# A change to a kernel

A Trainium2 kernel in raw Bass. Each change is traced through the code before it is run; then its result is given, and at the end why.

## The inputs

From the reference program:

~~~python
D_MODEL = 2048
BATCH = 1
SEQ = 256
DEPTH = 1
CHUNK = 64
SB_HEADS = 8
SB_HEAD_DIM = 128
SB_WIDTH = SB_HEADS * SB_HEAD_DIM
SB_QBLOCK = 128
HG_HEADS = 8
HG_KEY_DIM = 128
HG_VAL_DIM = 128
HG_WIDTH = HG_HEADS * HG_KEY_DIM
HG_VWIDTH = HG_HEADS * HG_VAL_DIM
RMS_EPS = 1e-6
PEER_HEADS = 8
PEER_HALF = 128
PEER_QDIM = 2 * PEER_HALF
N_KEYS = 128
N_EXPERTS = N_KEYS * N_KEYS
PEER_TOPK = 16
PEER_TOKBLOCK = 128
DEEPNORM_ALPHA = (2.0 * DEPTH) ** 0.25
DEEPNORM_BETA = (8.0 * DEPTH) ** -0.25
LN_EPS = 1e-5
IN_SIZES = (SB_WIDTH, SB_WIDTH, SB_WIDTH,
            HG_WIDTH, HG_WIDTH, HG_VWIDTH, HG_VWIDTH,
            D_MODEL, D_MODEL)
IN_OFFSETS = tuple(int(v) for v in np.cumsum(IN_SIZES)[:-1])
D_IN = int(sum(IN_SIZES))
kernel_name = "hybrid_sb_hgrn2_peer_deepnorm_block"
_drawn_inputs = setup_inputs
def setup_inputs(seed: int = 0) -> dict:
    key = jax.random.key(seed)
    ks = jax.random.split(key, 20)
    def nrm(k, shape, scale):
        return jax.random.normal(k, shape, jnp.float32) * scale
    L = DEPTH
    return {
        "x": nrm(ks[0], (BATCH, SEQ, D_MODEL), 1.0),
        "c": nrm(ks[1], (BATCH, D_MODEL), 1.0),
        "w_ada": nrm(ks[2], (L, D_MODEL, 6 * D_MODEL), 0.5 * D_MODEL ** -0.5),
        "b_ada": nrm(ks[3], (L, 6 * D_MODEL), 0.01),
        "w_in": nrm(ks[4], (L, D_MODEL, D_IN), D_MODEL ** -0.5),
        "hg_lb_logits": nrm(ks[5], (DEPTH + 1, HG_WIDTH), 0.1),
        "hg_norm_g": 1.0 + nrm(ks[6], (L, HG_VWIDTH), 0.02),
        "w_branch_a": nrm(ks[7], (L, SB_WIDTH, D_MODEL), SB_WIDTH ** -0.5),
        "w_branch_b": nrm(ks[8], (L, HG_VWIDTH, D_MODEL), HG_VWIDTH ** -0.5),
        "w_out": nrm(ks[9], (L, D_MODEL, D_MODEL), DEEPNORM_BETA * D_MODEL ** -0.5),
        "ln1_g": 1.0 + nrm(ks[10], (L, D_MODEL), 0.02),
        "ln1_b": nrm(ks[11], (L, D_MODEL), 0.02),
        "peer_wq": nrm(ks[12], (L, D_MODEL, PEER_HEADS * PEER_QDIM), D_MODEL ** -0.5),
        "peer_subkeys": nrm(ks[13], (L, PEER_HEADS, 2, N_KEYS, PEER_HALF), PEER_HALF ** -0.5),
        "peer_u": nrm(ks[14], (L, N_EXPERTS, D_MODEL), D_MODEL ** -0.5),
        "peer_v": nrm(ks[15], (L, N_EXPERTS, D_MODEL), DEEPNORM_BETA),
        "ln2_g": 1.0 + nrm(ks[16], (L, D_MODEL), 0.02),
        "ln2_b": nrm(ks[17], (L, D_MODEL), 0.02),
    }
def setup_inputs(seed=0):
    import zlib
    import numpy as np
    out = dict(_drawn_inputs(seed))
    spreads = {}
    factors = {'hg_norm_g': 3.181, 'ln2_g': 2.899, 'ln2_b': 2.826}
    for name, (base, spread) in spreads.items():
        noise = np.random.default_rng([zlib.crc32(name.encode()), seed]).standard_normal(out[name].shape)
        drawn = base * np.exp(spread * noise) if base else spread * noise
        out[name] = __import__('jax').numpy.asarray(drawn.astype(out[name].dtype))
    for name, factor in factors.items():
        out[name] = (out[name] * factor).astype(out[name].dtype)
    return out
~~~

## The kernel

This version passes the check below. Parts that the changes do not touch are left out, as marked.

~~~python
import itertools
import math
from contextlib import ExitStack, contextmanager
import numpy as np
import concourse.bass as bass
from concourse import mybir
F32 = mybir.dt.float32
U32 = mybir.dt.uint32
ALU = mybir.AluOpType
ACT = mybir.ActivationFunctionType
AX_X = mybir.AxisListType.X
ds = bass.ds
P = 128
TOKENS = 256
BLOCKS = TOKENS // P
D_MODEL = 2048
KT = D_MODEL // P
HEADS = 8
HEAD_DIM = 128
COLS = 256
PAIRS = HEADS * HEAD_DIM // COLS
CHUNK = KT * COLS
# ... lines 23 to 25 left out
TOPK = 16
SLOTS = HEADS * TOPK
N_KEYS = 128
# ... lines 29 to 35 left out
QUADS = 4
GROUP = P // QUADS
QCOLS = D_MODEL // QUADS
# ... lines 39 to 41 left out
Z_SCALE = 1.0 / math.sqrt(HEAD_DIM)
LOWEST = -3.0e38
EARLY_PAIRS = 3
# ... lines 45 to 53 stand in the diff
GATE0 = HGRN0 + 4 * PAIRS
GATES = D_MODEL // COLS
OUT0 = GATE0 + 3 * GATES
QUERY0 = OUT0 + D_MODEL // COLS
N_CHUNKS = QUERY0 + D_MODEL // COLS
C_IDENT = 0
C_ONES = C_IDENT + P
C_LATER = C_ONES + P
# ... lines 62 to 74 left out
    before = c[:, C_BEFORE:C_LEVELS].reshape(P, 3, P)
# ... lines 76 to 88 left out
class Steps:
    def __init__(self, engine, sem):
        self.engine, self.sem, self.base, self.n = engine, sem, 0, 0
    def step(self, instruction):
        instruction.then_inc(self.sem, 1)
        self.n += 1
    def settle(self):
        self.engine.wait_ge(*self.reached())
    def reached(self):
        return self.sem, self.base + self.n
    def link(self, instruction):
        self.step(instruction)
        self.settle()
    @contextmanager
    def loop(self, count, steps):
        before = self.base + self.n
# ... lines 105 to 109 left out
def block_kernel(nc, consts, x_rows, x_t, cond_cols, ada_early, ada_late, bias_cols, bias_late, w_early, weights, lb_logits, norm_gain,
                 ln_cols, ln_rows, subkeys_t, expert_u, expert_v, dense_u, x_mid, mod2, out):
    with ExitStack() as ctx:
        def sb(name, shape, dt=F32):
            return ctx.enter_context(nc.sbuf_tensor(name, shape, dt))
        def sem(name):
            return ctx.enter_context(nc.semaphore(name))
# ... lines 117 to 120 left out
        arena = sb("arena", [P, 7 * CHUNK])
        ring = [arena[:, s * CHUNK:(s + 1) * CHUNK].rearrange("p (k n) -> p k n", k=KT) for s in range(4)]
# ... lines 123 to 126 left out
        h2_t = arena[:, 6 * CHUNK:7 * CHUNK].rearrange("p (k t) -> p k t", k=KT)
# ... lines 128 to 130 left out
        xr = buf_a[:].rearrange("p (b n) -> p b n", b=BLOCKS)
# ... lines 132 to 135 left out
        h2 = buf_b[:].rearrange("p (b n) -> p b n", b=BLOCKS)
# ... lines 137 to 139 left out
        gate1, shift2, scale2 = (mod_rows[:, n * D_MODEL:(n + 1) * D_MODEL] for n in range(3))
        gate2q = mod_rows[:, 3 * D_MODEL:3 * D_MODEL + QCOLS]
        row = D_MODEL
        u_slot = [arena[:, s * row:(s + 1) * row] for s in (4, 5, 6, 7)] + [shift2]
# ... lines 144 to 152 left out
        ident, ones = cst[:, C_IDENT:C_ONES], cst[:, C_ONES:C_LATER]
        later = cst[:, C_LATER:C_BEFORE]
        before = cst[:, C_BEFORE:C_LEVELS]
# ... lines 156 to 169 left out
        gain2_col, bias2_col = cols[:, 194:210], cols[:, 210:226]
# ... lines 171 to 210 left out
        sk = part(2048).rearrange("p (c n) -> p c n", c=2 * HEADS)
        pq_t = [part(512) for _ in range(2)]
# ... lines 213 to 224 left out
        pos = sb("pos", [P, TOPK], U32)
        hilo = sb("hilo", [P, 2, TOPK], U32)
# ... lines 227 to 233 stand in the diff
        gates_q = part(BLOCKS * SLOTS).rearrange("p (b s) -> p b s", b=BLOCKS)
# ... lines 235 to 241 stand in the diff
        s_bias = sem("late_bias_loaded")
        loaded = [sem(f"slot{s}_loaded") for s in range(4)]
        used = [sem1(f"slot{s}_used") for s in range(4)]
# ... lines 245 to 259 left out
        s_on, s_tr, s_bt = sem("o_normed"), sem("o_transposed"), sem1("hgrn_ready")
        s_ea, s_eb, s_a, s_am, s_bm = sem1("ga_exp"), sem1("gb_exp"), sem("branch_a"), sem1("a_merged"), sem1("b_merged")
# ... lines 262 to 274 stand in the diff
        dense_used = [sem1(f"dense{s}_used") for s in range(2)]
        s_dact, s_tok, s_slot = sem("dense_act_ready"), sem("choice_transposed"), sem("choice_by_slot")
# ... lines 277 to 285 left out
        def wait_alone(engine, sem, value):
            engine.wait_ge(sem, value)
            engine.nop(nofuse=True)
        def wait_for_row(engine, row):
            engine.wait_ge(u_used[row % U_RING], 2 + row // U_RING)
        F_ATTN = (4, 4, 4, 4)
        F_HGRN = tuple(n + m * 2 for n, m in zip(F_ATTN, (1, 1, 1, 0)))
        F_GATE = tuple(n + PAIRS for n in F_HGRN)
        F_OUT = tuple(n + m * GATES for n, m in zip(F_GATE, (1, 1, 1, 0)))
        F_QUERY = tuple(n + 2 for n in F_OUT)
        F_END = tuple(n + m * 4 for n, m in zip(F_QUERY, (1, 1, 0, 0)))
# ... lines 297 to 303 stand in the diff
        def shares(steps, count):
            return {step: range(i * count // len(steps), (i + 1) * count // len(steps)) for i, step in enumerate(steps)}
        BEFORE_MASKS = 20
        DENSE_U_AT = shares(dense_steps[0], 4 * BEFORE_MASKS)
        for step, pieces in shares(dense_steps[1], 4 * (DENSE - BEFORE_MASKS)).items():
            DENSE_U_AT[step] = [4 * BEFORE_MASKS + i for i in pieces]
        DENSE_V_AT = shares(v_steps, 4 * DENSE)
        TOKENS_AT = shares(mask_steps, TOKENS)
        SOFT_AT = {choice_steps[4 * k - 2]: k for k in range(4, BLOCKS * HEADS)}
        BATCHES_OF_HEADS = [(0, 0, 1), (0, 1, 4), (0, 4, HEADS), (1, 0, HEADS)]
# ... lines 314 to 317 left out
        for step, pieces in DENSE_U_AT.items():
# ... lines 319 to 323 left out
        for step in row_order[:row_order.index((HEADS, TOPK - 1)) + 1]:
            if step in mask_steps and mask_steps.index(step) >= MIX_DELAY and mask_steps.index(step) % 4 == MIX_DELAY % 4:
                WEIGH_AT[step] = mixed
                DONE_TILES[mixed] = done
                mixed += 1
            for a in GELU_AT.get(step, ()):
                MIXED_AT.setdefault(step, []).append(a)
                DONE_TOKENS[a] = mixed * BATCH
# ... lines 332 to 337 stand in the diff
            sp.dma_start(cols[:, 128:160], bias_cols).then_inc(s_cols, 16)
            sp.dma_start(logits, lb_logits).then_inc(s_cols, 16)
            sp.dma_start(norm_col, norm_gain).then_inc(s_cols, 16)
            sp.dma_start(cols[:, 162:194], ln_cols).then_inc(s_cols, 16)
            for g in range(EARLY_STEPS):
                for a in range(2):
                    n = 2 * g + a
                    s = n % 4
                    sp.wait_ge(used[s], 1 + n // 4)
                    sp.dma_start(arena[:, s * CHUNK:(s + 1) * CHUNK], ada_early[n * P:(n + 1) * P, :]).then_inc(loaded[s], 16)
                sp.wait_ge(early_used[g % 2], 1 + g // 2)
                sp.dma_start(early_slot[g % 2].rearrange("p k n -> p (k n)"), w_early[g * P:(g + 1) * P, :])\
                    .then_inc(early_loaded[g % 2], 16)
                if g == 0:
                    sp.dma_start(buf_a[:], x_t).then_inc(s_x, 16)
            sp.dma_start(cst[:], consts).then_inc(s_const, 16)
            def stream(turns, first, slots, filled):
                with sp.Fori(0, turns) as i:
                    for s in slots:
                        sp.wait_ge(used[s], i + (1 + filled[s]))
                        sp.dma_start(arena[:, s * CHUNK:(s + 1) * CHUNK],
                                     weights[ds((i * len(slots) + first + s) * P, P), :]).then_inc(loaded[s], 16)
            stream(2, ATTN0, range(3), F_ATTN)
            stream(PAIRS, HGRN0, range(4), F_HGRN)
            stream(GATES, GATE0, range(3), F_GATE)
            sp.wait_ge(used[1], 1 + F_OUT[1])
            sp.dma_start(xr, x_rows).then_inc(s_xr, 16)
            stream(2, OUT0, range(4), F_OUT)
            sp.wait_ge(s_mg, 1 + GATES)
            sp.dma_start(sk, subkeys_t).then_inc(s_sk, 16)
            sp.wait_ge(s_row, 1 + 12)
# ... lines 369 to 375 stand in the diff
                sp.wait_ge(dense_used[a % 2], 1 + a // 2)
                sp.dma_start(dense_slot[a % 2], dense_u[a * P:(a + 1) * P, :]).then_inc(dense_loaded[a % 2], 16)
            def load_v_tile(a):
                t = DENSE + a
                sp.wait_ge(dense_used[t % 2], 1 + t // 2)
# ... lines 381 to 387 stand in the diff
                sp.dma_start(ln2q[j * GROUP:(j + 1) * GROUP], ln_rows[2:4, j * QCOLS:(j + 1) * QCOLS].partition_broadcast(GROUP))\
                    .then_inc(s_ln[1], 16)
            for a in range(2, DENSE):
                load_v_tile(a)
            for a in range(BLOCKS * QUADS):
                sp.wait_ge(s_fin, a + 1)
                for j in range(QUADS):
                    sp.dma_start(out[a * GROUP:(a + 1) * GROUP, j * QCOLS:(j + 1) * QCOLS],
                                 xo[j * GROUP:(j + 1) * GROUP, a // QUADS, a % QUADS]).then_inc(s_out, 16)
            sp.wait_ge(s_out, 16 * BLOCKS * QUADS * QUADS)
        @block.gpsimd
        def _(pool):
# ... lines 400 to 407 left out
            for g in range(2):
                with pool.Fori(0, KT // 2) as i:
                    for s in range(2):
                        pool.wait_ge(ada_used[s], i + (1 + g * KT // 2))
                        pool.dma_start(ada_slot[s], ada_late[ds((i * 2 + s) * P, P), g * ADA_COLS:(g + 1) * ADA_COLS])\
                            .then_inc(ada_loaded[s], 16)
            for s in range(2):
                pool.wait_ge(ada_used[s], 1 + KT)
            pool.dma_start(ln1, ln_rows[0:2, :].partition_broadcast(P)).then_inc(s_ln[0], 16)
            def gather_row(table, indices, n, e, slots, row_used, row_loaded):
                row = n * TOPK + e
                ring = len(slots)
                wait_alone(pool, row_used[row % ring], 1 + row // ring)
                column = n % HEADS * TOPK + e
                pool.indirect_dma_start(slots[row % ring], None, table,
                                        bass.IndirectOffsetOnAxis(ap=indices[:, n // HEADS, column:column + 1], axis=0),
                                        bounds_check=GATHERED - 1, oob_is_err=False)\
                    .then_inc(row_loaded[row % ring], 16)
            def gather_u(n, e):
# ... lines 427 to 444 stand in the diff
            for n in range(1, BLOCKS * HEADS):
                wait_alone(pool, s_ex, n + 1)
                for e in range(TOPK):
                    gather_u(n, e)
                    if e == 0 and n in (2, 5, HEADS + 1):
                        wait_alone(pool, s_exq, (2, 5, HEADS + 1).index(n) + 2)
# ... lines 451 to 457 left out
        def _(act_e):
# ... lines 459 to 461 left out
            run(cond_sig, cond_in, ACT.Exp, scale=-1.0).then_inc(s_sig, 1)
# ... lines 463 to 466 left out
            for g in range(EARLY_STEPS):
# ... lines 468 to 472 left out
                for k in range(2 * g, 2 * g + 2):
                    run(h_t[:, k], h_t[:, k], ACT.Identity, bias=shift1[:, k:k + 1], scale=scale1[:, k:k + 1]).then_inc(s_h, 1)
            def q_copy(pair, bank):
                run(qk_t[:, pair, 0], ps[:, bank, :].rearrange("p (h t) -> p h t", h=2), ACT.Copy, scale=Z_SCALE).then_inc(s_q, 1)
            def v_copy(pair):
                act_e.wait_ge(used[V_SLOTS[pair]], 1 + F_ATTN[V_SLOTS[pair]] + V_TURNS[pair] + 1)
                run(v_rows, ps[:, V_BANKS[pair], :].rearrange("p (b n) -> p b n", b=2), ACT.Copy).then_inc(s_v, 1)
# ... lines 480 to 483 left out
            for pair in range(PAIRS):
# ... lines 485 to 487 left out
                run(a_log, a_exp, ACT.Ln, bias=1.0).then_inc(s_log, 1)
# ... lines 489 to 492 left out
                if pair == EARLY_PAIRS - 1:
                    act_e.wait_ge(used[0], 1 + F_ATTN[0] + 2)
# ... lines 495 to 497 left out
            with me.loop(PAIRS, 5) as i:
                act_e.wait_ge(used[0], i + (1 + F_HGRN[0] + 1))
                act_e.wait_ge(s_bt, 1 + i)
                run(f_gate, ps[:, 0, :], ACT.Exp, scale=-1.0).then_inc(s_ef, 1)
                act_e.wait_ge(s_f, i * 2 + 2)
                run(f_log, f_gate, ACT.Ln).then_inc(s_lf, 1)
                act_e.wait_ge(used[1], i + (1 + F_HGRN[1] + 1))
                run(hq_t, ps[:, 1, :], ACT.Copy).then_inc(s_hq, 1)
# ... lines 506 to 508 left out
                act_e.wait_ge(used[2], i + (1 + F_HGRN[2] + 1))
                run(hv_rows, ps[:, 2, :].rearrange("p (b n) -> p b n", b=2), ACT.Copy).then_inc(s_hv, 1)
                act_e.wait_ge(s_cr, i + 1)
                run(cross_t, ps[:, 2, 0:256].rearrange("p (h t) -> p h t", h=2), ACT.Copy).then_inc(s_crr, 1)
# ... lines 513 to 518 left out
                run(rstd, rstd, ACT.Exp, scale=-0.5).then_inc(s_rs, 1)
                act_e.wait_ge(used[3], i + (1 + F_HGRN[3] + 1))
                run(g_exp, ps[:, 7, :], ACT.Exp, scale=-1.0).then_inc(s_eg, 1)
            with me.loop(GATES, 0) as i:
                act_e.wait_ge(used[0], i + (1 + F_GATE[0] + 1))
                act_e.wait_ge(s_am, 1 + i)
                run(ga_exp, ps[:, 0, :], ACT.Exp, scale=-1.0).then_inc(s_ea, 1)
                act_e.wait_ge(used[1], i + (1 + F_GATE[1] + 1))
                act_e.wait_ge(s_bm, 1 + i)
                run(gb_exp, ps[:, 1, :], ACT.Exp, scale=-1.0).then_inc(s_eb, 1)
            for n in range(12):
                act_e.wait_ge(s_mm, n + 1)
                run(mod_rows[:, n * 512:(n + 1) * 512], ps[:, 5 + n % 2, :], ACT.Copy).then_inc(s_row, 1)
            act_e.wait_ge(s_mm, 13)
            run(gate2q, ps[:, 5, :], ACT.Identity, bias=1.0).then_inc(s_row, 1)
            nc.scalar.preload_act_table_set("natural_log_exp_and_others")
            for b in range(BLOCKS):
                act_e.wait_ge(s_var, b + 1)
                me.link(run(ln_log[b], ln_mv[b][:, 1:2], ACT.Ln))
                run(ln_rstd[b], ln_log[b], ACT.Exp, scale=-0.5).then_inc(s_std, 1)
            act_e.wait_ge(s_std, BLOCKS)
            me.link(run(ln_log[1], ln_mv[1][:, 0:1], ACT.Copy, scale=-1.0))
# ... lines 541 to 552 stand in the diff
                run(own, own, ACT.Exp).then_inc(s_se, 1)
            def gelu(n):
                wait_for_row(act_e, (n + 1) * TOPK - 1)
                if n:
                    act_e.wait_ge(s_wgt, n)
                to_quads(lambda k, g: gel_q[k * GROUP:(k + 1) * GROUP, g * QUADS:(g + 1) * QUADS],
                         lambda k, g: act[n % 2][g * GROUP:(g + 1) * GROUP, k * QUADS:(k + 1) * QUADS], ACT.Gelu).then_inc(s_gel, 1)
            def to_quads(target, source, function):
# ... lines 561 to 566 left out
            def batch_to_quads(target, source, i):
                b, first, end = BATCHES_OF_HEADS[i]
# ... lines 569 to 572 left out
            def experts_to_quads(i):
                b, _, end = BATCHES_OF_HEADS[i]
                act_e.wait_ge(s_ex, b * HEADS + end)
                batch_to_quads(expert_q, expert, i).then_inc(s_exq, 1)
            def gates_to_quads(i):
                b, _, end = BATCHES_OF_HEADS[i]
                act_e.wait_ge(s_gl, b * HEADS + end)
                batch_to_quads(gates_q, gates_left, i).then_inc(s_gq, 1)
            def rstd_of_groups(turn, first, last):
                act_e.wait_ge(s_moment, turn + 1)
                me.link(run(q_log[:, first:last], q_mv[:, first:last, 1], ACT.Ln, bias=ln_eps))
                run(q_rstd[:, first:last], q_log[:, first:last], ACT.Exp, scale=-0.5).then_inc(s_std, 1)
# ... lines 585 to 599 left out
            def choice_by_slot(b):
# ... lines 601 to 606 left out
                run(minus_gate_t[:, t], ps[:, 6, 2 * P:3 * P], ACT.Copy, scale=-1.0).then_inc(s_slot, 1)
            def mask_cols(t):
# ... lines 609 to 611 left out
                me.link(run(distance[t // 2 % 2], keys, ACT.Abs, bias=minus_col_t[:, t:t + 1]))
                run(col_mask[:, t % MASKS], distance[t // 2 % 2], ACT.Relu, bias=gate_t[:, t:t + 1], scale=minus_gate_t[:, t:t + 1])\
                    .then_inc(s_col, 1)
            def keep(h, b, halves):
                s = h % 2
# ... lines 617 to 634 stand in the diff
                    act_e.wait_ge(used[s], 1 + F_QUERY[s] + h // 2 + 1)
# ... lines 636 to 643 stand in the diff
                if h == 0:
                    soft_exp(0)
                if h == 1:
                    experts_to_quads(0)
                if h == 3:
# ... lines 649 to 654 stand in the diff
                    soft_exp(3)
            for n in range(1, BLOCKS * HEADS):
# ... lines 657 to 682 left out
        def _(pe):
            mm = nc.tensor.matmul
# ... lines 685 to 697 left out
            for g in range(EARLY_STEPS):
                pe.wait_ge(used[(2 * g + 1) % 4], 2 + (2 * g + 1) // 4)
# ... lines 700 to 703 left out
                for k in range(2):
                    pe.wait_ge(s_h, 2 * g + k + 1)
                    for c in range(EARLY_TILES):
                        first, end = g == 0 and k == 0, g == EARLY_STEPS - 1 and k == 1
# ... lines 708 to 771 left out
            with pe.Fori(0, PAIRS) as i:
# ... lines 773 to 806 left out
                project_t(7, 3, h_t, halves=[1]).then_inc(used[3], 1)
# ... lines 808 to 812 left out
            with pe.Fori(0, GATES) as i:
                pe.wait_ge(loaded[0], i * 16 + (F_GATE[0] + 1) * 16)
                pe.wait_ge(s_ea, 1 + i)
                project_t(0, 0, h_t).then_inc(used[0], 1)
                pe.wait_ge(loaded[1], i * 16 + (F_GATE[1] + 1) * 16)
                pe.wait_ge(s_eb, 1 + i)
                project_t(1, 1, h_t).then_inc(used[1], 1)
                pe.wait_ge(loaded[2], i * 16 + (F_GATE[2] + 1) * 16)
# ... lines 821 to 823 left out
                project_t(3, 2, hgrn_t, BRANCH_KT, BRANCH_KT).then_inc(used[2], 1)
            def spread_mod_rows(which):
                for n in which:
                    if n > 1:
                        pe.wait_ge(s_row, n)
# ... lines 829 to 834 left out
                    mm(ps[:, 5 + n % 2, :], ones, mod_rows[:, n * 512:(n + 1) * 512], start=True, stop=True).then_inc(s_mm, 1)
            for s in range(2):
                pe.wait_ge(ada_used[s], 1 + KT)
            spread_mod_rows(range(4))
            pe.wait_ge(s_mg, 1 + GATES)
            for i in range(2):
                for s in range(4):
                    pe.wait_ge(loaded[s], (F_OUT[s] + i + 1) * 16)
                    if i:
                        pe.wait_ge(s_y, 2 + s)
                    project_rows(s, s, merged_t).then_inc(used[s], 1)
                    if (i, s) == (1, 0):
                        pe.wait_ge(s_modl, 16)
# ... lines 848 to 869 stand in the diff
                pe.wait_ge(v_loaded[row % V_RING], 16 * (row // V_RING + 1))
                for j in range(QUADS):
                    last = mm(ps[j * GROUP:(j + 1) * GROUP, n // HEADS * QUADS + g, :], spread_w[n % 2][:, e, :],
                              v_slot[row % V_RING][:, j * QCOLS:(j + 1) * QCOLS],
                              start=n % HEADS == 0 and e % QUADS == 0, stop=False, skip_group_check=True)
                last.then_inc(v_used[row % V_RING], 1)
            def turn_stats(turn, groups):
                pe.wait_ge(s_stat, turn + 1)
# ... lines 878 to 904 left out
            def transpose_choice(b):
# ... lines 906 to 909 left out
                nc.tensor.transpose(ps[:, 6, 2 * P:3 * P], gates[:, b, :], ident).then_inc(s_tok, 1)
            def spread_gates(t):
# ... lines 912 to 920 left out
                mm(ps[:, 6 + i % 2, t % BATCH * DENSE:(t % BATCH + 1) * DENSE], col_mask[:, t % MASKS], row_mask[i % 2][:, t % BATCH, :],
                   start=True, stop=True, skip_group_check=True).then_inc(s_gmm, 1)
            def score_half(h, c):
                s = h % 2
                for b in range(BLOCKS):
# ... lines 926 to 960 stand in the diff
                if n == FIRST_MASKS:
                    pe.wait_ge(s_gt, BLOCKS * HEADS)
# ... lines 963 to 981 left out
        def _(dve):
# ... lines 983 to 999 left out
            v.tensor_scalar(scale1_bias, scale1_bias, 1.0, None, ALU.add).then_inc(s_modc, 1)
            for g in range(EARLY_STEPS):
# ... lines 1002 to 1004 left out
                for a in range(2):
# ... lines 1006 to 1009 left out
                    for r in range(KT // 2):
# ... lines 1011 to 1013 left out
                        else:
                            row = v.scalar_tensor_tensor(out=total, in0=tile[:, r], scalar=factor, in1=total, op0=ALU.mult, op1=ALU.add)
# ... lines 1016 to 1048 left out
            with me.loop(PAIRS, 9) as i:
# ... lines 1050 to 1063 left out
                for h in range(2):
                    end = cum[:, h, 0, P - 1:P]
                    v.tensor_scalar(far[:, h, 0], cum[:, h, 0], -1.0, end, ALU.mult, ALU.add)
                    v.tensor_copy(far[:, h, 1], cum[:, h, 1])
                for n in range(LEVELS):
# ... lines 1069 to 1071 left out
                    end = c[:, :, 0, half - 1:half].to_broadcast([P, 256 // half, half])
# ... lines 1073 to 1116 left out
            with me.loop(GATES, 4) as i:
# ... lines 1118 to 1128 left out
                dve.wait_ge(used[2], i + (1 + F_GATE[2] + 1))
# ... lines 1130 to 1132 left out
                v.tensor_tensor(merged_t[:, ds(i * 2, 2), :], m_a.rearrange("p (h t) -> p h t", h=2),
                                m_b.rearrange("p (h t) -> p h t", h=2), ALU.add).then_inc(s_mg, 1)
            def gain_and_bias():
# ... lines 1136 to 1139 left out
                v.tensor_tensor(bias2_col, shifts, bias2_col, ALU.add).then_inc(s_colp, 1)
            dve.wait_ge(s_xr, 16)
            dve.wait_ge(s_row, 1 + 4)
            y = out_term
            for i in range(2):
                for s in range(4):
                    dve.wait_ge(used[s], i + (1 + F_OUT[s] + 1))
# ... lines 1147 to 1156 left out
                    if s % 2:
                        dve.wait_ge(s_y, i * 4 + (2 + s))
                        for b in range(BLOCKS):
                            me.step(v.bn_stats(ln_stats[b][:, i * 2 + s // 2:i * 2 + s // 2 + 1].rearrange("p a c -> p (a c)"),
                                               xr[:, b, (i * 4 + (s - 1)) * COLS:(i * 4 + (s + 1)) * COLS]))
            me.settle()
            def mean_and_variance(b):
                me.link(v.bn_aggr(ln_mv[b], ln_stats[b].rearrange("p a c -> p (a c)")))
                v.tensor_scalar(ln_mv[b][:, 1:2], ln_mv[b][:, 1:2], LN_EPS, None, ALU.add).then_inc(s_var, 1)
            for b in range(BLOCKS):
                mean_and_variance(b)
# ... lines 1168 to 1191 stand in the diff
                for value, scores in zip(values, source):
                    me.step(v.max(value[:, 0:8], scores))
                wait_alone(dve, *me.reached())
            def strike(values, indices, source, reduced):
                for j in range(len(source)):
                    me.step(v.max_index(indices[j][:, 0:8], values[j][:, 0:8], source[j]))
                    me.step(v.match_replace(reduced[j], values[j][:, 0:8], source[j], LOWEST))
                wait_alone(dve, *me.reached())
            def next8(values, indices, reduced):
                for value, left in zip(values, reduced):
                    me.step(v.max(value[:, 8:16], left))
                wait_alone(dve, *me.reached())
                for j in range(len(reduced)):
                    me.step(v.max_index(indices[j][:, 8:16], values[j][:, 8:16], reduced[j]))
                me.settle()
            def choice(k):
                b, h = k // HEADS, k % HEADS
                own = slice(h * TOPK, (h + 1) * TOPK)
# ... lines 1210 to 1220 stand in the diff
                wait_alone(dve, *me.reached())
                pairs, pairs_left = [cand.rearrange("p a c -> p (a c)")], [onehot[:, 0:256]]
                best8([best], pairs)
                strike([best], [pos[:]], pairs, pairs_left)
                yield
                next8([best], [pos[:]], pairs_left)
                v.tensor_scalar(gates[:, b, own], best, best[:, 0:1], None, ALU.subtract).then_inc(s_sd, 1)
                me.step(v.tensor_scalar(hilo[:, 0], pos[:], 4, None, ALU.logical_shift_right))
# ... lines 1229 to 1241 left out
            def normed_gates(k):
                b, h = k // HEADS, k % HEADS
                own = slice(h * TOPK, (h + 1) * TOPK)
                dve.wait_ge(s_se, k + 1)
                me.link(v.tensor_reduce(soft_sum, gates[:, b, own], AX_X, ALU.add))
# ... lines 1247 to 1249 left out
                v.scalar_tensor_tensor(out=gates_left[:, b, own], in0=halves_of[:, 0, b, own], scalar=float(FIRST_DENSE),
                                       in1=gates[:, b, own], op0=ALU.is_lt, op1=ALU.mult).then_inc(s_gl, 1)
# ... lines 1252 to 1263 stand in the diff
                dve.wait_ge(s_gel, n + 1)
                dve.wait_ge(s_gq, 1 + next(i for i, (c, first, end) in enumerate(BATCHES_OF_HEADS) if c == b and first <= h < end))
# ... lines 1266 to 1269 left out
                v.tensor_tensor(spread_w[n % 2], same_token.unsqueeze(1).to_broadcast([P, TOPK, GROUP]),
                                wgt_q.unsqueeze(2).to_broadcast([P, TOPK, GROUP]), ALU.mult).then_inc(s_wgt, 1)
                dve.wait_ge(s_wgt, n + 1)
            def add_to_rows(turn, groups):
                dve.wait_ge(s_xq, 16)
# ... lines 1275 to 1288 left out
            def moments(turn, groups):
                dve.wait_ge(s_turned, turn + 1)
# ... lines 1291 to 1295 left out
            def finish_group(turn, a):
                rows = xo[:, a // QUADS, a % QUADS]
                dve.wait_ge(s_ln[1], 16 * QUADS)
                dve.wait_ge(s_moment, turn + 1)
                me.link(v.scalar_tensor_tensor(out=rows, in0=rows, scalar=q_mv[:, a, 0:1], in1=ln2q[:, 0], op0=ALU.subtract, op1=ALU.mult))
                dve.wait_ge(s_std, BLOCKS + turn + 1)
# ... lines 1302 to 1352 left out
                    dve.wait_ge(s_dw, done // BATCH)
                    v.tensor_tensor(own, own, raw_act[a % 2][:, 0:done], ALU.mult).then_inc(s_raw, 1)
# ... lines 1355 to 1363 stand in the diff
                    reduce_row(n, e)
                    if n == 1 and e == 0:
                        weigh(0)
                    if (n, e) in choice_steps:
# ... lines 1368 to 1370 left out
                    if (n, e) in mask_steps:
                        step = mask_steps.index((n, e))
# ... lines 1373 to 1396 left out
def kernel(x, c, w_ada, b_ada, w_in, hg_lb_logits, hg_norm_g, w_branch_a, w_branch_b, w_out,
# ... lines 1398 to 1415 left out
    weights = np.concatenate([attention, woven(hg_f, hg_q, hg_i, hg_g), woven(gate_a, gate_b, branches),
# ... lines 1417 to 1442 left out
    x_mid = nc.dram_tensor("x_mid", (P, BLOCKS * D_MODEL), F32, kind="Internal").ap()
# ... lines 1444 to 1447 left out
~~~

## The check

Each version is built for the chip and then run in the instruction-level simulator with its race detector on. The run must end, and the outputs must be finite and agree with the reference within bounds. A version can fail by a data race, a semaphore race, a deadlock, NaN or inf, wrong values, a read of memory that it has not written, or a refusal by the build. The simulator fills memory that was never written with NaN and refuses most reads of bytes that still belong to an earlier tile.

## Change 1, to the kernel above

~~~diff
--- before.py
+++ after.py
@@ -45,9 +45,7 @@
 EARLY_TILES = EARLY_PAIRS * 2 * COLS // P
 EARLY_STEPS = KT // 2
 MOD_COLS = 4 * P
-TRANSPOSED_BANKS = (0, 1, 2, 3, 4, 7, 5, 0)
-BY_VECTOR = (0, 1, 3, 5)
-BY_SCALAR = (2, 4, 6, 7)
+TURNED = 4
 V_BANKS, V_SLOTS, V_TURNS = (7, 2, 2, 2), (0, 1, 2, 2), (0, 0, 0, 1)
 ATTN0 = 0
 HGRN0 = ATTN0 + PAIRS + 2
@@ -227,7 +225,7 @@
         expert = sb("expert", [P, BLOCKS, SLOTS], U32)
         mod2_rows = rest[0:2 * KT, 0, :]
         first_source = pq_t[1][:, 0:256].rearrange("p (c n) -> p c n", c=2)
-        late = pq_t[0][:, 0:256].rearrange("p (c n) -> p c n", c=2)
+        first_query = pq_t[1][:, 256:512]
         act = [part(TOPK) for _ in range(2)]
         gel_q, wgt_q = part(TOPK), part(TOPK)
         gates_left = part(BLOCKS * SLOTS).rearrange("p (b s) -> p b s", b=BLOCKS)
@@ -235,7 +233,7 @@
         col_t = part(TOKENS)
         distance = [pq_t[1][:, n * N_KEYS:(n + 1) * N_KEYS] for n in range(2)]
         raw_act = [pq_t[0][:, n * TOKENS:(n + 1) * TOKENS] for n in range(2)]
-        products = [xr[:, 1], sk.rearrange("p c n -> p (c n)")]
+        products = [h2[:, 1], xr[:, 1], xr[:, 1]] + [sk.rearrange("p c n -> p (c n)")] * (BLOCKS * HEADS - 3)
         expert_q = sb("expert_q", [P, BLOCKS, SLOTS], U32)
         ps = ctx.enter_context(nc.psum_tensor("ps", [P, 8, 512], F32))
         s_const, s_x, s_cols = sem("const_loaded"), sem("x_loaded"), sem("cols_loaded")
@@ -262,13 +260,14 @@
         s_mm, s_row, s_mg = sem("mod_row_products"), sem1("mod_rows_ready"), sem1("merged_ready")
         s_xr, s_ln, s_sk = sem("x_rows_loaded"), [sem("ln1_loaded"), sem("ln2_loaded")], sem("subkeys_loaded")
         s_modst, s_modl, s_mcol, s_colp = sem("mod_row_stored"), sem("mod_rows_loaded"), sem("mod2_cols_turned"), sem("norm_cols_ready")
-        s_x1, s_mid, s_xq = sem("x_mid_ready"), sem("x_mid_stored"), sem("x_quads_loaded")
+        s_x1, s_mid, s_xq = sem("x_mid_ready"), [sem("x_mid0_stored"), sem("x_mid1_stored")], sem("x_quads_loaded")
         s_stat, s_turned, s_moment = sem("quad_stats_ready"), sem("quad_stats_turned"), sem("row_moments_ready")
         s_y, s_var, s_std, s_xn, s_fin = sem1("out_added"), sem("ln_var"), sem("ln_rstd"), [sem("x_normed0"), sem("x_normed1")], sem("rows_final")
-        s_h2, s_h2p = sem("h2_ready"), sem("x_transposed")
+        s_h2, s_h2p, s_h2r = sem("h2_rows_ready"), sem("x_transposed"), sem("h2_turned_back")
         s_h2v, s_h2a = sem("h2t_by_vector"), sem("h2t_by_scalar")
         s_pq, s_ks, s_kept = sem("pq_ready"), sem("key_scores"), sem("scores_kept")
-        s_half, s_pq_half, s_ks_half, s_first = sem("query_half"), sem("pq_half_ready"), sem("key_scores_half"), sem("first_scores_kept")
+        s_q0, s_q0r, s_q0t, s_pq0 = sem("first_query"), sem("first_query_rows"), sem("first_query_turned"), sem("first_pq_ready")
+        s_ks0, s_first = sem("first_key_scores"), sem("first_scores_kept")
         s_sd, s_se, s_ex, s_gt = sem("soft_in"), sem("soft_exp"), sem("experts_ready"), sem("gates_ready")
         s_exq, s_gq, s_gl = sem("experts_in_quads"), sem("gates_in_quads"), sem("gathered_gates_ready")
         dense_loaded = [sem(f"dense{s}_loaded") for s in range(2)]
@@ -297,7 +296,7 @@
         FIRST_MASKS = 5
         FIRST_BESIDE = 8
         row_order = [(n, e) for n in range(BLOCKS * HEADS) for e in range(TOPK)]
-        choice_steps = row_order[1:TOPK // 2:2] + [row_order[TOPK + i * 64 // 56] for i in range(56)]
+        choice_steps = row_order[4:12:2] + [row_order[TOPK + i * 64 // 56] for i in range(56)]
         dense_steps = [row_order[TOPK + FIRST_BESIDE + 1:5 * TOPK], row_order[5 * TOPK:9 * TOPK - 4]]
         mask_steps = [(n, e) for n in range(FIRST_MASKS, HEADS + 1) for e in range(TOPK)]
         v_steps = [(n, e) for n in range(HEADS + 2, HEADS + 6) for e in range(TOPK)]
@@ -332,6 +331,10 @@
                 done += 1
         DONE_TILES[mixed] = done
         assert done == DENSE and mixed == BATCHES - 1, (done, mixed)
+        def store_residual(engine, b):
+            for g in range(QUADS):
+                engine.dma_start(x_mid.rearrange("(j t) (a c) -> a t j c", t=GROUP, c=QCOLS)[b * QUADS + g],
+                                 xr[g * GROUP:(g + 1) * GROUP, b].rearrange("t (j c) -> t j c", j=QUADS)).then_inc(s_mid[b], 16)
         @block.sync
         def _(sp):
             sp.dma_start(cols[:, 0:16], cond_cols).then_inc(s_cols, 16)
@@ -369,7 +372,13 @@
             sp.dma_start(mod2, mod_rows[0:1, D_MODEL:3 * D_MODEL]).then_inc(s_modst, 16)
             sp.wait_ge(s_modst, 16)
             sp.dma_start(mod2_rows, mod2.rearrange("o (j p) -> (o j) p", p=P)).then_inc(s_modl, 16)
-            stream(4, QUERY0, range(2), F_QUERY)
+            for c in range(HEADS):
+                s = c % 2
+                sp.wait_ge(used[s], 1 + F_QUERY[s] + c // 2)
+                sp.dma_start(arena[:, s * CHUNK:(s + 1) * CHUNK], weights[(QUERY0 + c) * P:(QUERY0 + c + 1) * P, :]).then_inc(loaded[s], 16)
+                if c == 2:
+                    sp.wait_ge(s_x1, 2)
+                    store_residual(sp, 1)
             for s in range(2):
                 sp.wait_ge(used[s], 1 + F_END[s])
             for a in range(DENSE):
@@ -381,7 +390,8 @@
                 sp.dma_start(dense_slot[t % 2], expert_v[GATHERED + a * P:GATHERED + (a + 1) * P, :]).then_inc(dense_loaded[t % 2], 16)
             for a in range(2):
                 load_v_tile(a)
-            sp.wait_ge(s_mid, 16 * BLOCKS * QUADS)
+            for b in range(BLOCKS):
+                sp.wait_ge(s_mid[b], 16 * QUADS)
             sp.dma_start(xq.rearrange("p b g c -> p (b g c)"), x_mid).then_inc(s_xq, 16)
             sp.wait_ge(s_gmm, TOKENS)
             for j in range(QUADS):
@@ -427,18 +437,16 @@
                 gather_row(expert_u, expert, n, e, u_slot, u_used, u_loaded)
             def gather_v(n, e):
                 gather_row(expert_v, expert_q, n, e, v_slot, v_used, v_loaded)
-            for b in range(BLOCKS):
-                pool.wait_ge(s_x1, b + 1)
-                for g in range(QUADS):
-                    pool.dma_start(x_mid.rearrange("(j t) (a c) -> a t j c", t=GROUP, c=QCOLS)[b * QUADS + g],
-                                   xr[g * GROUP:(g + 1) * GROUP, b].rearrange("t (j c) -> t j c", j=QUADS)).then_inc(s_mid, 16)
+            pool.wait_ge(s_x1, 1)
+            store_residual(pool, 0)
             wait_alone(pool, s_ex, 1)
             for e in range(TOPK):
                 if e == U_RING - 1:
-                    wait_alone(pool, s_h2, BLOCKS)
+                    wait_alone(pool, s_modst, 16)
                 gather_u(0, e)
                 early = e - (TOPK - 2 * V_RING + 1)
                 if early == 0:
+                    wait_alone(pool, s_x1, 2)
                     wait_alone(pool, s_exq, 1)
                 if early >= 0 and early % 2 == 0:
                     gather_v(0, early // 2)
@@ -541,12 +549,13 @@
             me.link(run(ln_log[1], ln_log[1], ACT.Copy, scale=ln_rstd[1]))
             run(xr[:, 1], xr[:, 1], ACT.Identity, bias=ln_log[1], scale=ln_rstd[1]).then_inc(s_xn[1], 1)
             act_e.wait_ge(s_colp, 1)
-            for j in BY_SCALAR:
-                act_e.wait_ge(s_h2p, j + 1)
-                for k in (2 * j, 2 * j + 1):
-                    last = run(h2_t[:, k], ps[:, TRANSPOSED_BANKS[j], k % 2 * TOKENS:(k % 2 + 1) * TOKENS], ACT.Identity,
-                               bias=bias2_col[:, k:k + 1], scale=gain2_col[:, k:k + 1])
-                last.then_inc(s_h2a, 1)
+            def h2_cols_by_scalar(b):
+                for g in range(TURNED):
+                    act_e.wait_ge(s_h2p, b * TURNED + g + 1)
+                    for k in (4 * g + 1, 4 * g + 3):
+                        run(h2_t[:, k, b * P:(b + 1) * P], ps[:, g, k % 4 * P:(k % 4 + 1) * P], ACT.Identity,
+                            bias=bias2_col[:, k:k + 1], scale=gain2_col[:, k:k + 1]).then_inc(s_h2a, 1)
+            h2_cols_by_scalar(0)
             def soft_exp(k):
                 own = gates[:, k // HEADS, k % HEADS * TOPK:(k % HEADS + 1) * TOPK]
                 act_e.wait_ge(s_sd, k + 1)
@@ -617,18 +626,28 @@
                 return run(kept_scores[b][:, 2 * h + halves.start:2 * h + halves.stop, :],
                            ps[:, 4 + b, (2 * s + halves.start) * N_KEYS:(2 * s + halves.stop) * N_KEYS].rearrange("p (c n) -> p c n", n=N_KEYS),
                            ACT.Copy)
-            def first_scores():
-                act_e.wait_ge(s_half, 1)
-                run(pq_t[0][:, 0:TOKENS], ps[:, 6, 0:TOKENS], ACT.Copy).then_inc(s_pq_half, 1)
-                act_e.wait_ge(s_ks_half, 1)
-                run(first_source[:, 0, :], ps[:, 4, 0:N_KEYS], ACT.Copy).then_inc(s_first, 1)
-                me.step(keep(0, 1, slice(0, 1)))
-                act_e.wait_ge(used[0], 1 + F_QUERY[0] + 1)
-                run(pq_t[0][:, TOKENS:2 * TOKENS], ps[:, 7, TOKENS:2 * TOKENS], ACT.Copy).then_inc(s_pq, 1)
-                act_e.wait_ge(s_ks, 1)
-                run(first_source[:, 1, :], ps[:, 4, N_KEYS:2 * N_KEYS], ACT.Copy).then_inc(s_first, 1)
-                keep(0, 1, slice(1, 2)).then_inc(s_kept, 1)
-            first_scores()
+            def h2_rows(b, groups):
+                for g in groups:
+                    act_e.wait_ge(s_h2r, b * TURNED + g + 1)
+                    run(h2[:, b, g * 512:(g + 1) * 512], ps[:, g, :], ACT.Copy).then_inc(s_h2, 1)
+            def first_query_rows(b):
+                act_e.wait_ge(s_q0, b + 1)
+                run(first_query, ps[:, 6 + b, 0:2 * P], ACT.Copy).then_inc(s_q0r, 1)
+            def first_pq(b):
+                act_e.wait_ge(s_q0t, b + 1)
+                return run(pq_t[0].rearrange("p (c t) -> p c t", c=2)[:, :, b * P:(b + 1) * P],
+                           ps[:, 6 + b, 2 * P:4 * P].rearrange("p (c t) -> p c t", c=2), ACT.Copy)
+            first_query_rows(0)
+            first_pq(0).then_inc(s_pq0, 1)
+            act_e.wait_ge(s_ks0, 1)
+            run(first_source, ps[:, 4, 0:2 * N_KEYS].rearrange("p (c n) -> p c n", c=2), ACT.Copy).then_inc(s_first, 1)
+            h2_cols_by_scalar(1)
+            first_query_rows(1)
+            h2_rows(0, (0, 1))
+            first_pq(1).then_inc(s_pq, 1)
+            h2_rows(0, (2, 3))
+            act_e.wait_ge(s_ks, 1)
+            keep(0, 1, slice(0, 2)).then_inc(s_kept, 1)
             for h in range(HEADS):
                 s = h % 2
                 if h:
@@ -636,8 +655,7 @@
                     run(pq_t[s], ps[:, 6 + s, :], ACT.Copy).then_inc(s_pq, 1)
                     act_e.wait_ge(s_ks, h + 1)
                     if h == 1:
-                        act_e.wait_ge(s_h2, 1)
-                        act_e.wait_ge(s_mid, 16 * BLOCKS * QUADS)
+                        act_e.wait_ge(s_mid[0], 16 * QUADS)
                     for b in range(BLOCKS):
                         last = keep(h, b, slice(0, 2))
                     last.then_inc(s_kept, 1)
@@ -649,6 +667,8 @@
                     soft_exp(1)
                     gates_to_quads(0)
                 if h == 5:
+                    wait_for_row(act_e, TOPK - 1)
+                    h2_rows(1, range(TURNED))
                     gelu(0)
                     soft_exp(2)
                 if h == 6:
@@ -848,22 +868,52 @@
                         nc.tensor.transpose(ps[:, 4, 0:2 * KT], mod2_rows, ident[0:2 * KT, 0:2 * KT]).then_inc(s_mcol, 1)
                     if i == 0:
                         spread_mod_rows(((4, 5, 6), (7, 8), (9, 10), (11, 12))[s])
-            def transposed(b, j):
-                for k in (2 * j, 2 * j + 1):
-                    last = nc.tensor.transpose(ps[:, TRANSPOSED_BANKS[j], k % 2 * TOKENS + b * P:k % 2 * TOKENS + (b + 1) * P],
-                                               xr[:, b, k * P:(k + 1) * P], ident)
+            def turn(b, groups):
+                pe.wait_ge(s_xn[b], 1)
+                for g in groups:
+                    for k in range(4 * g, 4 * g + 4):
+                        last = nc.tensor.transpose(ps[:, g, k % 4 * P:(k % 4 + 1) * P], xr[:, b, k * P:(k + 1) * P], ident)
+                    last.then_inc(s_h2p, 1)
+            def turn_back(b, groups):
+                for g in groups:
+                    for k in range(4 * g, 4 * g + 4):
+                        last = nc.tensor.transpose(ps[:, g, k % 4 * P:(k % 4 + 1) * P], h2_t[:, k, b * P:(b + 1) * P], ident)
+                    last.then_inc(s_h2r, 1)
+            def query_of_first(b):
+                for k in range(KT):
+                    if k % 2 == 0:
+                        pe.wait_ge(s_h2v, b * KT // 2 + k // 2 + 1)
+                    else:
+                        pe.wait_ge(s_h2a, b * KT // 2 + k // 2 + 1)
+                    last = mm(ps[:, 6 + b, 0:2 * P], h2_t[:, k, b * P:(b + 1) * P], ring[0][:, k, :], start=k == 0, stop=k == KT - 1)
+                last.then_inc(s_q0, 1)
+            def turn_query(b):
+                pe.wait_ge(s_q0r, b + 1)
+                for c in range(2):
+                    last = nc.tensor.transpose(ps[:, 6 + b, (2 + c) * P:(3 + c) * P], first_query[:, c * P:(c + 1) * P], ident)
+                last.then_inc(s_q0t, 1)
+            def score_first(b):
+                for c in range(2):
+                    last = mm(ps[:, 4 + b, c * N_KEYS:(c + 1) * N_KEYS], pq_t[0][:, c * TOKENS + b * P:c * TOKENS + (b + 1) * P],
+                              sk[:, c, :], start=True, stop=True)
                 return last
-            pe.wait_ge(s_colp, 1)
-            for first, end in ((0, 6), (6, 8)):
-                pe.wait_ge(s_xn[0], 1)
-                if first:
-                    pe.wait_ge(s_h2v, 1)
-                for j in range(first, end):
-                    transposed(0, j)
-                pe.wait_ge(s_xn[1], 1)
-                for j in range(first, end):
-                    transposed(1, j).then_inc(s_h2p, 1)
+            turn(0, range(TURNED))
+            pe.wait_ge(loaded[0], (F_QUERY[0] + 1) * 16)
+            pe.wait_ge(s_row, 1 + 13)
+            query_of_first(0)
+            turn(1, (0, 1))
+            turn_query(0)
+            turn(1, (2, 3))
             pe.wait_ge(s_sk, 16)
+            pe.wait_ge(s_pq0, 1)
+            score_first(0).then_inc(s_ks0, 1)
+            query_of_first(1)
+            nc.tensor.nop().then_inc(used[0], 1)
+            turn_back(0, (0, 1))
+            turn_query(1)
+            turn_back(0, (2, 3))
+            pe.wait_ge(s_pq, 1)
+            score_first(1).then_inc(s_ks, 1)
             def weigh_row(n, e):
                 row = n * TOPK + e
                 g = e // QUADS
@@ -926,35 +976,29 @@
                     last = mm(ps[:, 4 + b, (2 * s + c) * N_KEYS:(2 * s + c + 1) * N_KEYS],
                               pq_t[s][:, c * TOKENS + b * P:c * TOKENS + (b + 1) * P], sk[:, 2 * h + c, :], start=True, stop=True)
                 return last
-            for h in range(HEADS):
+            for h in range(1, HEADS):
                 s = h % 2
                 pe.wait_ge(loaded[s], (F_QUERY[s] + h // 2 + 1) * 16)
                 for i in range(4):
                     for k in range(8 * (i % 2), 8 * (i % 2) + 8):
-                        if h == 0 and i < 2 and k % 2 == 0:
-                            if k // 2 in BY_VECTOR:
-                                pe.wait_ge(s_h2v, BY_VECTOR.index(k // 2) + 1)
-                            else:
-                                pe.wait_ge(s_h2a, BY_SCALAR.index(k // 2) + 1)
-                        last = mm(ps[:, 6 + max(s, i // 2 if h == 0 else 0), i // 2 * TOKENS:(i // 2 + 1) * TOKENS], ring[s][:, k, i // 2 * P:(i // 2 + 1) * P],
+                        last = mm(ps[:, 6 + s, i // 2 * TOKENS:(i // 2 + 1) * TOKENS], ring[s][:, k, i // 2 * P:(i // 2 + 1) * P],
                                   h2_t[:, k, :], start=k == 0, stop=k == KT - 1)
                     if i == 3:
                         last.then_inc(used[s], 1)
-                    if h == 0 and i == 1:
-                        last.then_inc(s_half, 1)
-                    if h == 0 and i == 2:
-                        pe.wait_ge(s_pq_half, 1)
-                        score_half(h, 0).then_inc(s_ks_half, 1)
                     if h == HEADS - 2 and i == 0:
                         pe.wait_ge(s_wgt, 1)
+                        pe.wait_ge(s_h2, BLOCKS * TURNED)
                     if h >= HEADS - 2:
                         weigh_row(0, 4 * (h - HEADS + 2) + i)
                 pe.wait_ge(s_pq, h + 1)
                 if h > 1:
                     pe.wait_ge(s_kept, h - 1)
-                for c in range(1 if h == 0 else 0, 2):
+                for c in range(2):
                     last = score_half(h, c)
                 last.then_inc(s_ks, 1)
+                if h == 4:
+                    pe.wait_ge(s_h2, TURNED)
+                    turn_back(1, range(TURNED))
             pe.wait_ge(s_kept, HEADS)
             for n in range(1, BLOCKS * HEADS + 1):
                 pe.wait_ge(s_wgt, n)
@@ -1168,24 +1212,21 @@
             dve.wait_ge(s_std, 1)
             v.tensor_scalar(xr[:, 0], xr[:, 0], ln_mv[0][:, 0:1], ln_rstd[0], ALU.subtract, ALU.mult).then_inc(s_xn[0], 1)
             dve.wait_ge(s_colp, 1)
-            for j in BY_VECTOR:
-                dve.wait_ge(s_h2p, j + 1)
-                for k in (2 * j, 2 * j + 1):
-                    last = v.tensor_scalar(h2_t[:, k], ps[:, TRANSPOSED_BANKS[j], k % 2 * TOKENS:(k % 2 + 1) * TOKENS],
-                                           gain2_col[:, k:k + 1], bias2_col[:, k:k + 1], ALU.mult, ALU.add)
-                last.then_inc(s_h2v, 1)
-            dve.wait_ge(s_h2p, KT // 2)
-            dve.wait_ge(s_ln[0], 16)
-            for b in range(BLOCKS):
+            def h2_cols_by_vector(b):
+                for g in range(TURNED):
+                    dve.wait_ge(s_h2p, b * TURNED + g + 1)
+                    for k in (4 * g, 4 * g + 2):
+                        v.tensor_scalar(h2_t[:, k, b * P:(b + 1) * P], ps[:, g, k % 4 * P:(k % 4 + 1) * P],
+                                        gain2_col[:, k:k + 1], bias2_col[:, k:k + 1], ALU.mult, ALU.add).then_inc(s_h2v, 1)
+            def residual_rows(b):
+                dve.wait_ge(s_ln[0], 16)
                 dve.wait_ge(s_xn[b], 1)
+                dve.wait_ge(s_h2p, (b + 1) * TURNED)
                 me.link(v.tensor_tensor(xr[:, b], xr[:, b], ln1[:, 0], ALU.mult))
                 v.tensor_tensor(xr[:, b], xr[:, b], ln1[:, 1], ALU.add).then_inc(s_x1, 1)
-            def modulated_rows(b):
-                dve.wait_ge(s_row, 1 + 13)
-                dve.wait_ge(s_x1, b + 1)
-                me.link(v.scalar_tensor_tensor(out=h2[:, b], in0=scale2, scalar=1.0, in1=xr[:, b], op0=ALU.add, op1=ALU.mult))
-                v.tensor_tensor(h2[:, b], h2[:, b], shift2, ALU.add).then_inc(s_h2, 1)
-            modulated_rows(0)
+            h2_cols_by_vector(0)
+            residual_rows(0)
+            h2_cols_by_vector(1)
             def spread(a, n):
                 return a.unsqueeze(2).to_broadcast([P, n, TOPK])
             def best8(values, source):
@@ -1210,11 +1251,10 @@
                 values, indices = [top_v[:, c] for c in range(2)], [top_i[:, c] for c in range(2)]
                 source = [first_source[:, c] if k == 0 else kept_scores[b][:, 2 * h + c, :] for c in range(2)]
                 left = [rest[:, c] for c in range(2)]
-                for own_halves in ((slice(0, 1), slice(1, 2)) if k == 0 else (slice(0, 2),)):
-                    wait_alone(dve, *((s_first, own_halves.stop) if k == 0 else (s_kept, h + 1)))
-                    best8(values[own_halves], source[own_halves])
-                    strike(values[own_halves], indices[own_halves], source[own_halves], left[own_halves])
-                    next8(values[own_halves], indices[own_halves], left[own_halves])
+                wait_alone(dve, *((s_first, 1) if k == 0 else (s_kept, h + 1)))
+                best8(values, source)
+                strike(values, indices, source, left)
+                next8(values, indices, left)
                 yield
                 me.step(v.tensor_copy(top_if, top_i[:]))
                 me.step(v.tensor_tensor(cand, spread(top_v[:, 0], TOPK), top_v[:, 1].unsqueeze(1).to_broadcast([P, TOPK, TOPK]), ALU.add))
@@ -1252,12 +1292,16 @@
             def reduce_row(n, e):
                 row = n * TOPK + e
                 s = row % U_RING
+                if n % HEADS == 0 and e == 0:
+                    dve.wait_ge(s_h2, (n // HEADS + 1) * TURNED)
+                if n == 1 and e == 0:
+                    dve.wait_ge(s_mid[1], 16 * QUADS)
                 if n == 3 and e == 0:
                     dve.wait_ge(s_kept, HEADS)
                 if row:
                     dve.wait_ge(u_used[(row - 1) % U_RING], 2 + (row - 1) // U_RING)
                 dve.wait_ge(u_loaded[s], 16 * (row // U_RING + 1))
-                v.tensor_tensor_reduce(out=products[n > 2], in0=u_slot[s], in1=h2[:, n // HEADS], scale=1.0, scalar=0.0,
+                v.tensor_tensor_reduce(out=products[n], in0=u_slot[s], in1=h2[:, n // HEADS], scale=1.0, scalar=0.0,
                                        op0=ALU.mult, op1=ALU.add, accum_out=act[n % 2][:, e:e + 1]).then_inc(u_used[s], 1)
             def weigh(n):
                 b, h = n // HEADS, n % HEADS
@@ -1355,9 +1399,7 @@
             picks = choices()
             for _ in range(4):
                 next(picks)
-            modulated_rows(1)
-            dve.wait_ge(s_h2, BLOCKS)
-            dve.wait_ge(s_mid, 16 * BLOCKS * QUADS)
+            residual_rows(1)
             block0 = block0_rows()
             for n in range(BLOCKS * HEADS):
                 for e in range(TOPK):
~~~

### Trace

1. Hunks in order.
 - Constants: `TURNED = 4` replaces the bank and half tables.
 - Buffers: `first_query` is `pq_t[1][:, 256:512]`; `products[0]` is `h2[:, 1]`, n=1,2 use `xr[:, 1]`, the rest `sk`.
 - Semaphores: `s_mid` becomes a pair; `s_h2r`, `s_q0`, `s_q0r`, `s_q0t`, `s_pq0`, `s_ks0` are new.
 - `choice_steps` starts `row_order[4:12:2]`.
 - `store_residual` is shared by sp (block 1) and pool (block 0); the query stream is unrolled.
 - Pool: `s_h2` wait becomes `s_modst`; `s_x1` 2 moves before the first `gather_v`.
 - ACT: odd h2 columns, `h2_rows`, `first_query_rows`, `first_pq`; at h=5 block 1 rows.
 - PE: `turn`, `turn_back`, `query_of_first`, `turn_query`, `score_first`; the loop starts at h=1.
 - DVE: even h2 columns, `residual_rows`, one-pass choice 0, new waits in `reduce_row`.

2. Column counts. Each group g increments `s_h2v` for k=4g, 4g+2 and `s_h2a` for 4g+1, 4g+3: 8 each per block. PE waits `b * KT // 2 + k // 2 + 1`: k=0 needs 1, k=1 needs 1, k=15 needs 8; block 1 k=0 needs 9, k=15 needs 16. All are reached.

3. Banks 0-3. `turn(0)` waits `s_xn[0]`, which follows the DVE reads of the out projection. `turn(1, (0, 1))` overwrites block 0 data; `query_of_first(0)` before it waited for 8 and 8, so both readers finished. `turn_back(0)` follows the waits for 16 and 16. `turn_back(1)` at h=4 waits `s_h2` 4, the four ACT copies of block 0. `weigh_row(0, ...)` at h=6 waits `s_h2` 8.

4. Removed `pe.wait_ge(s_colp, 1)`: can bank 4 be overwritten while the modulation columns are read? `score_first(0)` waits `s_pq0`; ACT issues that only after its own `act_e.wait_ge(s_colp, 1)`. Bank 5 (n=12) and bank 6 (n=11) are drained by `pe.wait_ge(s_row, 1 + 13)`.

5. Banks 6 and 7. Query b accumulates in columns 0:256 of bank 6+b with one start. Transposes into 256:512 come after the group is over, and `s_q0r` guards them. The h=1 query writes bank 7 after `pe.wait_ge(s_pq, 1)`, which follows the ACT read. Score columns for h=2 (0:256 of banks 4, 5) wait `s_kept` 1, after both first-score reads.

6. `pq_t`. `first_query_rows(1)` overwrites what `turn_query(0)` read; ACT had waited `s_q0t` 1 in `first_pq(0)`. At h=1 ACT overwrites all of `pq_t[1]`: PE's read ended with `s_q0t` 2, and DVE's reads of `first_source` ended before `s_sd` 1, which `soft_exp(0)` waits for. `first_pq` writes c, b at `c*256 + b*128`, the offsets that `score_first` reads. Orientation: h2_t as lhsT gives token rows by 256 query columns, and the two transposes restore columns by tokens.

7. Values of h2. Previously rows were made from scale2 and shift2. Now `turn_back` transposes the modulated `h2_t` into the same token rows. `h2_t` stays valid for it: sp's load of `xq`, which overwrites it, stands behind the waits for both `F_END` values, and `turn_back(1)` at h=4 precedes the matmuls that complete those counts on PE, whose matmuls complete in order.

8. Scratch `products[0] = h2[:, 1]`. ACT writes real rows after `wait_for_row(act_e, 15)`: `u_used[0] >= 2 + 3` with a ring of 5 shown by `u_slot`. Initial 1 plus rows 0, 5, 10, 15 makes 5. Row 15 waited for row 14, so all scratch writes are finished. n=8 waits `s_h2` 8. For n=1, `xr[:, 1]` becomes scratch after `s_mid[1]` reaches 64, four DMAs of 16.

9. `xr`. `residual_rows(b)` waits `(b + 1) * TURNED` of `s_h2p`, so PE's reads are over. ACT's wait for `s_mid[0]` 64 remains before h=1 scores; the dropped `s_h2` wait guarded a read of `xr` that no longer exists. The placement of `kept_scores` is left out.

10. Pool slot `shift2`. Its remaining late reader is the mod2 store, finished at `s_modst` 16; sp issued it after `s_row` 13, so the spreading matmuls are over too. `v_slot` is left out; a slot on ln1 would be covered by `s_x1` 2 before the first `gather_v`.

11. Deadlock. sp at c=2 issues the load before waiting `s_x1` 2; DVE reaches `residual_rows(1)` after four picks that need only `s_first` and its own steps, and the h=1 chunk is already issued. Pool's `s_exq` 1 comes from ACT h=1, which needs `s_mid[0]`, issued by pool earlier. DVE rows 4 to 10 of n=0 need `s_kept` 2. ACT h=3 needs `s_sd` 2 from those rows. At h=5 ACT waits row 15; PE's `turn_back(1)` at h=4 does not depend on it. PE h=6 waits `s_wgt` 1, from `weigh(0)` after row 16. No cycle appears.

12. `used[0]`: `nc.tensor.nop().then_inc(used[0], 1)`, then h=2, 4, 6 make 4; `used[1]` gets h=1, 3, 5, 7. Is slot 0 free when the nop fires? sp overwrites `ring[0]` for c=2 on this count. The Trainium skill (PSUM) says an increment on a trailing nop may fire with the matmul still in flight. On the chip that is a real write-after-read hazard. The nop lacks the `nofuse=True` that `wait_alone` takes. How the simulator counts a separate nop is not shown; this stays open.

13. Same-bank readers: DVE reads columns 0 and 2 of bank g while ACT reads 1 and 3, unordered; the Trainium skill (PSUM) calls that a collision on silicon. Does the check refuse it? The passing version allows a similar overlap: PE scores h wait only `s_kept` h-1, so `keep(h-1)` can read banks 4 and 5 while PE writes their other columns. Bytes are disjoint in both cases. This is evidence of tolerance, not proof.

14. Weighing. Counts, values and buffer lifetimes close. The riskiest new access is sp's load over `ring[0]` behind the nop, closed only if that increment follows PE order, `last.then_inc(s_q0, 1)` standing just before it. A data race there, or the shared bank of step 13, is the alternative. The forecast is a pass with limited confidence.

Verdict before the run: it passes the check (chance of passing: 60 in 100).

### Result

The version failed with a data race.

~~~text
PsumBankConflict: PSUM bank conflict (core 0): Activation READ(ps) and the earlier DVE READ(ps) both use PSUM bank 0, partitions 0-31, and nothing orders them: the earlier instruction is DVE instruction #543 and engine Activation is only synchronized with DVE instructions through #541.
Prior Instruction I-10575 : DVE TensorScalarPtr out=[dt.float32@arena_set+25088:[[28672, 128], [1, 128]]] in=[dt.float32@ps_set+256:[[4096, 128], [1, 128]], dt.float32@cols_set+196:[[226, 128], [1, 1]], dt.float32@cols_set+212:[[226, 128], [1, 1]]] op0=AluOpType.mult reverse0=False op1=AluOpType.add reverse1=False apply_transpose=False is_tensor_scalar_addr=False is_scalar_tensor_tensor=False is_tensor_tensor_scan=False negate_second_output=False  update:S[h2t_by_vector]++1
Current Instruction I-3450 : ACT Activation wait:S[x_transposed]>=1 out=[dt.float32@arena_set+24832:[[28672, 128], [1, 128]]] in=[dt.float32@ps_set+128:[[4096, 128], [1, 128]], dt.float32@cols_set+211:[[226, 128], [1, 1]], dt.float32@cols_set+195:[[226, 128], [1, 1]], 0] func=ActivationFunctionType.Identity  update:S[h2t_by_scalar]++1
~~~

## Trying a fix

Step 13 found it: in bank 0 the DVE read at `ps_set+256` is column 2 of group 0, Activation's at `ps_set+128` column 1. Each bank needs one reader. Step 12's nop must also wait for `s_q0` 2, or `ring[0]` stays exposed.

~~~diff
--- before.py
+++ after.py
@@ -551,7 +551,7 @@
             act_e.wait_ge(s_colp, 1)
             def h2_cols_by_scalar(b):
-                for g in range(TURNED):
+                for g in range(1, TURNED, 2):
                     act_e.wait_ge(s_h2p, b * TURNED + g + 1)
-                    for k in (4 * g + 1, 4 * g + 3):
+                    for k in range(4 * g, 4 * g + 4):
                         run(h2_t[:, k, b * P:(b + 1) * P], ps[:, g, k % 4 * P:(k % 4 + 1) * P], ACT.Identity,
                             bias=bias2_col[:, k:k + 1], scale=gain2_col[:, k:k + 1]).then_inc(s_h2a, 1)
@@ -882,8 +882,8 @@
             def query_of_first(b):
                 for k in range(KT):
-                    if k % 2 == 0:
-                        pe.wait_ge(s_h2v, b * KT // 2 + k // 2 + 1)
+                    if k // 4 % 2 == 0:
+                        pe.wait_ge(s_h2v, b * KT // 2 + k // 8 * 4 + k % 4 + 1)
                     else:
-                        pe.wait_ge(s_h2a, b * KT // 2 + k // 2 + 1)
+                        pe.wait_ge(s_h2a, b * KT // 2 + k // 8 * 4 + k % 4 + 1)
                     last = mm(ps[:, 6 + b, 0:2 * P], h2_t[:, k, b * P:(b + 1) * P], ring[0][:, k, :], start=k == 0, stop=k == KT - 1)
                 last.then_inc(s_q0, 1)
@@ -909,4 +909,5 @@
             score_first(0).then_inc(s_ks0, 1)
             query_of_first(1)
+            pe.wait_ge(s_q0, 2)
             nc.tensor.nop().then_inc(used[0], 1)
             turn_back(0, (0, 1))
@@ -1214,7 +1215,7 @@
             dve.wait_ge(s_colp, 1)
             def h2_cols_by_vector(b):
-                for g in range(TURNED):
+                for g in range(0, TURNED, 2):
                     dve.wait_ge(s_h2p, b * TURNED + g + 1)
-                    for k in (4 * g, 4 * g + 2):
+                    for k in range(4 * g, 4 * g + 4):
                         v.tensor_scalar(h2_t[:, k, b * P:(b + 1) * P], ps[:, g, k % 4 * P:(k % 4 + 1) * P],
                                         gain2_col[:, k:k + 1], bias2_col[:, k:k + 1], ALU.mult, ALU.add).then_inc(s_h2v, 1)
~~~

DVE now reads only banks 0 and 2, ACT only 1 and 3. Each still makes 8 increments per block; the waits of `query_of_first` rise 1 to 4, then 5 to 8, on either semaphore, so banks are drained before reuse. The added wait counts both increments of `s_q0`, both issued by then, and cannot deadlock. The placement of left-out buffers and the later unchecked handoffs remain the risk; a pass is likelier than not. Chance of passing: 77 in 100.

The patched version passed the check.

The pass confirms that giving each bank one column reader removes the conflict; the patched version was not run on a chip. The split cures the fault and keeps the change's aim. It gives up alternating ACT and DVE columns within a bank. Two sentences of the try go too far. ACT does not read only banks 1 and 3: `h2_rows` later reads all four. Those reads wait for `s_h2r`, which PE raises only after `query_of_first(1)` has waited for 16 on both column semaphores, so they are ordered after the DVE reads. Nor does a bank need a single reader: two engines may read it if their reads are ordered. The added `s_q0` wait is not proven by any run of its own, and it holds PE until the query matmuls end; a transpose in `turn_back(0, (0, 1))` could carry `used[0]` instead.

## Why change 1 failed

Two engines that evacuate one PSUM bank need an order between their reads; a shared wait on the producer gives none. Every group had this fault, in both blocks. The rule comes from the message and from the Trainium skill (PSUM): a ScalarE read with a VectorE read on one bank and quadrant raises `PSUM_COLLISION`, even at disjoint columns, and mostly returns wrong data. A chip would be harmed when the reads overlap in time. Before the change, `BY_VECTOR` and `BY_SCALAR` gave the engines different banks, except bank 0, which passed from DVE to ACT behind a wait.

The trace in hindsight. Step 13 found the exact pair, then dismissed it by analogy: "The passing version allows a similar overlap". That claim is false. ACT issues `keep(h-1)` before `run(pq_t[s], ps[:, 6 + s, :], ACT.Copy).then_inc(s_pq, 1)` on a strict FIFO queue, and PE waits `s_pq` at `h + 1` before scoring h. The earlier kernel also kept these readers apart: `BY_VECTOR` used banks 0, 1, 3, 7 and `BY_SCALAR` used 2, 4, 5, 0, with the reuse of bank 0 behind `pe.wait_ge(s_h2v, 1)`. "Bytes are disjoint" decides nothing, because the unit is the bank within a quadrant.

Step 3 compared readers with the next writer only, never with each other. Step 14 then called sp's load over `ring[0]` the riskiest access and ranked the shared bank second; the shared bank was what the check refused.

Step 12's nop is a real hazard on a chip; no run shows it. In the patched version the nop stands behind `pe.wait_ge(s_q0, 2)`. That count comes from the last matmul that reads `ring[0]` for the first head, so the release of the slot no longer rests on the nop's own timing.

To carry over. When two engines access PSUM, check the bank and quadrant of each pair of accesses, reads against reads included. Where both are the same, find an order between the two, directly or through a third engine; disjoint columns and a shared wait on the producer do not order them.
